# A change to a kernel

A Trainium2 kernel in Tile. Each change is traced through the code before it is run; then its result is given, and at the end why.

## The inputs

From the reference program:

~~~python
D_MODEL = 2048
BATCH = 1
SEQ = 1024
DEPTH = 1
DEC_BATCH = 1
DEC_SEQ = 256
PAST_LEN = 128
GRID_W = 64
NA_HEADS = 8
NA_HEAD_DIM = 128
NA_WIDTH = NA_HEADS * NA_HEAD_DIM
NA_WIN_ROWS = 8
NA_WIN_COLS = 16
ML_HEADS = 4
ML_HEAD_DIM = 256
ML_WIDTH = ML_HEADS * ML_HEAD_DIM
ML_CHUNK = 64
ML_CONV_W = 5
MIX_WIDTH = NA_WIDTH + ML_WIDTH
N_GATE_COLS = 2 * 2 * ML_HEADS
PROJ_COLS = 4 * NA_WIDTH + 5 * ML_WIDTH + N_GATE_COLS
RMS_EPS = 1e-6
kernel_name = 'hymba_na2d_mlstm_bidir_encoder'
_drawn_inputs = setup_inputs
def setup_inputs(seed: int = 0) -> dict:
    key = jax.random.key(seed)
    ks = jax.random.split(key, 12)
    nrm = jax.random.normal
    x_prompt = nrm(ks[0], (BATCH, SEQ, D_MODEL), jnp.float32)
    x_sample = nrm(ks[1], (DEC_BATCH, DEC_SEQ, D_MODEL), jnp.float32)
    ln_w = 1.0 + 0.02 * nrm(ks[2], (DEPTH, D_MODEL), jnp.float32)
    w_in = nrm(ks[3], (DEPTH, D_MODEL, PROJ_COLS), jnp.float32) * (D_MODEL ** -0.5)
    na_rpb = 0.1 * nrm(ks[4], (DEPTH, NA_HEADS, 2 * NA_WIN_ROWS - 1, 2 * NA_WIN_COLS - 1), jnp.float32)
    ml_conv_w = nrm(ks[5], (DEPTH, ML_CONV_W, 2 * ML_WIDTH), jnp.float32) * (ML_CONV_W ** -0.5)
    ml_conv_b = 0.02 * nrm(ks[6], (DEPTH, 2 * ML_WIDTH), jnp.float32)
    ig_b = 0.1 * nrm(ks[7], (DEPTH, 2, 1, ML_HEADS), jnp.float32)
    fg_b = jnp.linspace(3.0, 6.0, ML_HEADS, dtype=jnp.float32)[None, None, None, :] + 0.1 * nrm(ks[8], (DEPTH, 2, 1, ML_HEADS), jnp.float32)
    ml_gate_b = jnp.concatenate([ig_b, fg_b], axis=2)
    ml_norm_w = 1.0 + 0.02 * nrm(ks[9], (DEPTH, ML_WIDTH), jnp.float32)
    w_out = nrm(ks[10], (DEPTH, MIX_WIDTH, D_MODEL), jnp.float32) * (MIX_WIDTH ** -0.5)
    final_norm_w = 1.0 + 0.02 * nrm(ks[11], (D_MODEL,), jnp.float32)
    return {'x_prompt': x_prompt, 'x_sample': x_sample, 'ln_w': ln_w, 'w_in': w_in, 'na_rpb': na_rpb,
            'ml_conv_w': ml_conv_w, 'ml_conv_b': ml_conv_b, 'ml_gate_b': ml_gate_b, 'ml_norm_w': ml_norm_w,
            'w_out': w_out, 'final_norm_w': final_norm_w}
def setup_inputs(seed=0):
    import zlib
    import numpy as np
    out = dict(_drawn_inputs(seed))
    spreads = {}
    factors = {'ln_w': 6.038, 'na_rpb': 7.48, 'ml_conv_b': 8.0, 'ml_norm_w': 8.0, 'final_norm_w': 2.903}
    for name, (base, spread) in spreads.items():
        noise = np.random.default_rng([zlib.crc32(name.encode()), seed]).standard_normal(out[name].shape)
        drawn = base * np.exp(spread * noise) if base else spread * noise
        out[name] = __import__('jax').numpy.asarray(drawn.astype(out[name].dtype))
    for name, factor in factors.items():
        out[name] = (out[name] * factor).astype(out[name].dtype)
    return out
~~~

## The kernel

This version passes the check below. Parts that the changes do not touch are left out, as marked.

~~~python
from contextlib import ExitStack
import concourse.bass as bass
import concourse.tile as tile
from concourse import mybir
from concourse.masks import make_identity
from concourse._compat import with_exitstack
F32 = mybir.dt.float32
F32R = mybir.dt.float32r
AF = mybir.ActivationFunctionType
ALU = mybir.AluOpType
P = 128
D = 2048
KT = D // P
TS = 256
TP = 1024
TT = TS + TP
GA, GB = 768, 512
GSZ, GOF = (GA, GB), (0, GA)
NA_H, ML_H = 8, 4
EPS = 1e-6
NEG = -1.0e30
NCH = 56
# ... lines 23 to 30 stand in the diff
LAG = 2
XFIRST = (0, 1, 8, 9, 2, 3, 10, 11, 4, 5)
QT0, KT0, GT0, QK0, OT0, ZT0 = 0, 8, 16, 24, 40, 48
@with_exitstack
def kernel_body(
# ... lines 36 to 50 left out
):
    nc = tc.nc
    V, S, G, PE, DM = nc.vector, nc.scalar, nc.gpsimd, nc.tensor, nc.sync
    const = ctx.enter_context(tc.tile_pool(name="const", bufs=1))
    dram = ctx.enter_context(tc.tile_pool(name="spill", bufs=1, space=bass.MemoryType.DRAM))
    ps = ctx.enter_context(tc.tile_pool(name="ps", bufs=3, space=bass.MemoryType.PSUM))
    def f(ap):
# ... lines 58 to 71 stand in the diff
    ones = const.tile([P, P], F32, tag="ones", name="ones")
    G.memset(ones, 1.0)
    def tri(t, cm, base, fill_true):
        G.memset(t, fill_true[0])
        G.affine_select(
# ... lines 77 to 81 left out
    G.memset(mhalf, -0.5)
    lnw_sb = const.tile([P, KT], F32, tag="lnw", name="lnw_sb")
    DM.dma_start(lnw_sb, lnw)
    gt = const.tile([P, TT // P, 16], F32, tag="gt", name="gt")
    rcs = [const.tile([P, 6], F32, tag=f"rstdc{g}", name=f"rstdc{g}") for g in range(2)]
    ssq = [const.tile([P, 6, 2], F32, tag=f"ssq{g}", name=f"ssq{g}") for g in range(2)]
    def rsqrt_mean(out, ssum, n, count):
        G.tensor_scalar(out, ssum, 1.0 / count, EPS, op0=ALU.mult, op1=ALU.add)
        G.tensor_tensor(out, out, mhalf[:, :n], op=ALU.pow)
    def x_raw(pool, shape, tag, bufs, g, k):
        raw = pool.tile([P, shape], F32, tag=tag, name=f"xr{g}_{k}", bufs=bufs)[:, : GSZ[g]]
        DM.dma_start(raw, xT[:, k, GOF[g] : GOF[g] + GSZ[g]])
        return raw
    def x_square(g, i):
        t, q = divmod(i, 2)
        r0 = GOF[g] + t * P
        raw = wa.tile([P, 1024], F32, tag="ra", name=f"xq{g}_{i}", bufs=NRA)
        DM.dma_start(raw, xtok[r0 : r0 + P, q * 1024 : (q + 1) * 1024])
        S.activation(raw, raw, AF.Square, accum_out=ssq[g][:, t, q : q + 1])
    def x_rstd(g):
        n = GSZ[g] // P
        rc = rcs[g][:, :n]
        V.tensor_reduce(rc, ssq[g][:, :n], axis=mybir.AxisListType.X, op=ALU.add)
        rsqrt_mean(rc, rc, n, float(D))
    def x_stats(g, dgs):
        rc, rb = rcs[g], rbs[g]
        n = GSZ[g] // P // 2
        for c in range(2):
            b = bank("a", f"rsps{g}_{c}")
            dg = dgs(c)
            for t in range(n):
                ts_ = slice(t * P, (t + 1) * P)
                V.tensor_scalar(
                    dg[:, ts_], ident, rc[:, c * n + t : c * n + t + 1], None, op0=ALU.mult
# ... lines 116 to 121 left out
    def x_split(raw, k, g):
        h, l = x_pair(k, f"x{g}_{k}")
        S.mul(h, raw, lnw_sb[:, k : k + 1])
# ... lines 125 to 128 left out
    def split(hi, lo, src, scale=None):
        if scale is None:
            S.copy(hi, src)
            V.tensor_tensor(lo, src, f(hi), op=ALU.subtract)
        else:
            S.mul(hi, src, scale)
            V.scalar_tensor_tensor(lo, src, scale, f(hi), op0=ALU.mult, op1=ALU.subtract)
# ... lines 136 to 141 stand in the diff
        else:
            V.tensor_tensor(o, src, rb, op=ALU.mult)
    r_ctx, a_ctx = ExitStack(), ExitStack()
    xr = r_ctx.enter_context(tc.tile_pool(name="xr", bufs=1, side="right"))
    xa = a_ctx.enter_context(tc.tile_pool(name="xa", bufs=1))
    wa = a_ctx.enter_context(tc.tile_pool(name="wa", bufs=2))
    xb11, xg = {}, {}
    for kk in range(8):
        xpool = xr if kk < 4 else xa
        xb11[kk] = xpool.tile([P, 2, HALF], F32R, tag=f"xb{kk}", name=f"xb{kk}")
        for g_ in range(3):
            xg[g_, kk] = xpool.tile([P, 2, 2, HALF], F32R, tag=f"xg{g_}_{kk}", name=f"xg{g_}_{kk}")
    rbs = [xa.tile([P, GA], F32, tag="rstdb0", name="rstdb0"), None]
    XSLOT = {2: (0, 0), 3: (0, 1), 6: (1, 0), 5: (1, 1), 4: (2, 0), 7: (2, 1)}
    def xop(i, kk, b_):
        if i == 1:
            return xb11[kk][:, b_]
        g_, c = XSLOT[i]
        return xg[g_, kk][:, b_, c]
    def mm_c(o, w, x, first, last):
        for m, (a_, b_) in enumerate(((0, 0), (0, 1), (1, 0))):
            PE.matmul(o, w(a_), x(b_), start=first and m == 0, stop=last and m == 2)
    def pc(name):
        return wa.tile([P, GA], F32, tag="pc", name=name, bufs=NPC)
    def wsa(name):
        return wa.tile([P, 2, 256], F32R, tag="wsa", name=name, bufs=NWS)
    def first_tiles():
        names = ("pr", "pr", "pr", "a", "a", "a", "a", "a")
        pb = [bank(t, f"fb{j}")[:, :HALF] for j, t in enumerate(names)]
        raw = {}
        def ops(g_, kk):
            if (g_, kk) not in xg:
                xg[g_, kk] = xa.tile([P, 2, 2, HALF], F32R, tag=f"xg{g_}_{kk}", name=f"xg{g_}_{kk}")
# ... lines 175 to 177 left out
        def load(kk, h):
            if kk == 7:
                r = pc(f"xr{kk}_{h}")
            elif h == 0:
                tag = f"xg2_{kk + 4}" if kk < 4 else f"xg1_{kk + 1}"
                t = xa.tile([P, 2, GA], F32, tag=tag, name=f"xr{kk}")
# ... lines 184 to 187 left out
            n = GA if kk else HALF
            for c in range(0, GA, n):
                DM.dma_start(r[:, c : c + n], xT[:, kk + 8 * h, c : c + n])
        def scale(kk, h):
            r = raw[kk, h]
            n = GA if kk else HALF
            for c in range(0, GA, n):
                S.mul(r[:, c : c + n], r[:, c : c + n], lnw_sb[:, kk + 8 * h : kk + 8 * h + 1])
        def sums(kk):
            r0, r1 = raw[kk, 0], raw[kk, 1]
            V.tensor_tensor(r1, r1, r0, op=ALU.subtract)
            V.tensor_tensor(r0[:, HALF:], r0[:, HALF:], r0[:, :HALF], op=ALU.subtract)
            V.tensor_tensor(r0[:, :HALF], r1[:, HALF:], r0[:, :HALF], op=ALU.add)
# ... lines 201 to 204 left out
        for kk in range(8):
            wr = wa.tile([P, 1024], F32, tag="ra", name=f"fr{kk}", bufs=NRA)
# ... lines 207 to 217 left out
            def wsplit(h):
                for g_ in range(2):
                    t = wsa(f"fw{kk}_{h}{g_}")
                    hi, lo = (t[:, z].rearrange("p (j c) -> p j c", j=2) for z in range(2))
                    split_a(hi, lo, wv[:, g_, :, h, :])
                    ws[h, g_] = t
            r0 = raw[kk, 0]
            xb = xb11[kk][:, 0], xb11[kk][:, 1]
            t12 = wa.tile([P, 2, HALF], F32R, tag="pc", name=f"fx{kk}", bufs=NPC)
            if kk:
                scale(kk, 0)
                wsplit(0)
                split_a(*xb, r0[:, :HALF])
                split_a(t12[:, 0], t12[:, 1], r0[:, HALF:])
            else:
                split(*xb, r0[:, :HALF], lnw_sb[:, 0:1])
                wsplit(0)
                split(t12[:, 0], t12[:, 1], r0[:, HALF:], lnw_sb[:, 0:1])
                scale(kk, 0)
            scale(kk, 1)
            wsplit(1)
            split_a(slot(0, kk, 0), slot(0, kk, 1), raw[kk, 1])
            xs = {
                (0, 0): lambda b_: xb11[kk][:, b_], (0, 1): lambda b_: t12[:, b_],
                (1, 0): lambda b_: xop(2, kk, b_), (1, 1): lambda b_: xop(3, kk, b_),
            }
            for h in range(2):
                for j in (0, 2, 4, 6, 1, 3, 5, 7) if kk == 0 else range(8):
                    n, c = j // 2, j % 2
                    mm_c(
                        pb[j], lambda a_: ws[h, n // 2][:, a_, (n % 2) * P : (n % 2 + 1) * P],
# ... lines 249 to 254 left out
        Cn = [pc(f"fo{n}") for n in range(4)]
        for j in range(8):
            o = Cn[j // 2][:, (j % 2) * HALF : (j % 2 + 1) * HALF]
            if j % 2:
                V.tensor_copy(o, pb[j])
            else:
                S.copy(o, pb[j])
        yield
        for kk in range(8 - LAG, 8):
            for i in range(4):
                x_square(0, 4 * (kk - 8 + LAG) + 4 + i)
                if i % 2:
                    yield
            sums(kk)
            yield
        x_rstd(0)
        dgt = pc("xdg0")
# ... lines 272 to 281 stand in the diff
            bias=cb_sb[:, ct : ct + 1], scale=cw_sb[:, ct, 2:3],
        )
        for j in (0, 1, 3, 4):
            a = max(pad - j, 0)
            V.scalar_tensor_tensor(
                dst[:, a:n], src[:, a + j - pad : n + j - pad], cw_sb[:, ct, j : j + 1],
                dst[:, a:n], op0=ALU.mult, op1=ALU.add,
            )
            yield
        S.activation(src[:, :n], dst[:, :n], AF.Tanh, scale=0.5)
        V.scalar_tensor_tensor(
            dst[:, :n], src[:, :n], 1.0, dst[:, :n], op0=ALU.add, op1=ALU.mult
        )
    def finish_a(n1, Cn):
        nm = f"A{n1}"
        for j in range(2):
            if n1 >= NCH:
                break
            if QK0 <= n1 < OT0:
                ct = n1 - QK0 + j
# ... lines 302 to 309 stand in the diff
                    th = pc(f"{nm}th{j}")
                    S.activation(th, Cn[j], AF.Tanh, scale=0.5)
                    V.scalar_tensor_tensor(Cn[j], th, 1.0, Cn[j], op0=ALU.add, op1=ALU.mult)
                DM.dma_start(pT[n1 + j][:, 0:GA], Cn[j])
            yield
        if n1 >= NCH:
            yield
            yield
            for tt in range(GA // P):
# ... lines 319 to 327 stand in the diff
        tags = ("pr", "pr", "pr", "a", "a", "a", "a")
        order = (1, 5, 6, 4, 7, 2, 3)
        bk = {i: bank(t, f"{nm}b{i}")[:, :HALF] for i, t in zip(order, tags)}
        Cn, C = [], []
        def scaled(q):
            out_scaled(C[q], C[q], rbs[0][:, (q % 2) * HALF : (q % 2 + 1) * HALF], n1)
        def plus(q, src, i):
            V.tensor_tensor(C[q], C[src], bk[i], op=ALU.add)
        def fold(i):
            if i == 1:
                S.copy(C[0], bk[1])
            elif i == 6:
                plus(1, 0, 6)
            elif i == 7:
# ... lines 342 to 347 left out
            elif i == 2:
                plus(0, 0, 2)
                scaled(0)
            elif i == 3:
                plus(1, 1, 3)
                scaled(1)
        for r in range(4):
            if r == 2 and hook is not None:
                hook()
            if r == 3:
                Cn += [pc(f"{nm}c{j}") for j in range(2)]
                C += [Cn[q // 2][:, (q % 2) * HALF : (q % 2 + 1) * HALF] for q in range(4)]
            raw = wa.tile([P, 1024], F32, tag="ra", name=f"{nm}r{r}", bufs=NRA)
            DM.dma_start(raw, w_in[n1 // 2, r])
            A = {(j, f_): raw[:, (2 * j + f_) * 256 :][:, :256] for j in range(2) for f_ in range(2)}
            def summed(i, x, y_, op):
                t = wa.tile([P, 256], F32, tag="wt", name=f"{nm}t{r}{i}", bufs=NWT)
                G.tensor_tensor(t, x, y_, op=op)
                return t
            src = {1: A[0, 0], 4: A[1, 1], 2: A[0, 1]}
            for i in order:
                if i == 5:
                    src[5] = summed(5, A[1, 0], A[1, 1], ALU.add)
                elif i == 6:
                    src[6] = summed(6, src[5], A[0, 0], ALU.subtract)
                elif i == 7:
                    src[7] = summed(7, A[0, 0], A[1, 0], ALU.subtract)
                elif i == 3:
                    src[3] = summed(3, A[0, 1], src[6], ALU.subtract)
                t = wsa(f"{nm}s{r}{i}")
                split_a(t[:, 0], t[:, 1], src[i])
                for q in range(2):
                    kk = 2 * r + q
                    mm_c(
                        bk[i], lambda a_: t[:, a_, q * P : (q + 1) * P],
                        lambda b_: xop(i, kk, b_), kk == 0, kk == 7,
# ... lines 384 to 386 left out
                elif i in (5, 4, 2):
                    next(bg, None)
        for _ in bg:
# ... lines 390 to 392 left out
        raw = wa.tile([P, 1024], F32, tag="ra", name="gAw", bufs=NRA)
# ... lines 394 to 399 left out
        for i, src in enumerate((*ab, *ext)):
# ... lines 401 to 421 left out
        for tt in range(GA // P):
# ... lines 423 to 443 left out
    def second_pools():
        r_ctx.close()
        for name, bufs in (("wb", 2), ("xp0", 1)):
            pools.append(ctx.enter_context(tc.tile_pool(name=name, bufs=bufs, side="right")))
    bg = opening
    for i, n1 in enumerate(order):
# ... lines 450 to 457 left out
    for _ in bg:
        pass
    a_ctx.close()
    wb, xp0 = pools
    late = ctx.enter_context(tc.tile_pool(name="late", bufs=1))
    mask_f, mask_b = (
        tri(late.tile([P, P], F32, tag=n, name=n), cm, 0, (0.0, NEG))
# ... lines 465 to 467 left out
    def po(name):
        return wb.tile([P, 520], F32, tag="po", name=name, bufs=NPO)
    def w_piece(src, name):
        raw = wb.tile([P, 1024], F32, tag="wraw", name=f"wr_{name}", bufs=2)
        dst = raw
        if len(src.shape) == 3:
            dst = raw.rearrange("p (j c) -> p j c", j=2)
        DM.dma_start(dst, src)
        return raw
    def w_split(raw, lo_, hi_, name):
        n = hi_ - lo_
        t = wb.tile([P, 2, 544], F32R, tag="wsp", name=f"ws_{name}", bufs=4)
        split(t[:, 0, :n], t[:, 1, :n], raw[:, lo_:hi_])
        return t
    FORTH = ((0, 1), (0, 0), (1, 0))
    def proj_pair(n1, X, late=False):
        pb = [bank("pr", f"pc{n1}_{j}") for j in range(2)]
        for r in range(4):
            raw = w_piece(w_in[n1 // 2, r], f"{n1}_{r}")
            t = [w_split(raw, j * 512, j * 512 + 512, f"{n1}_{r}{j}") for j in range(2)]
            for f_ in range(2):
                for q in range(2):
# ... lines 490 to 492 left out
                    for j, passes in enumerate((FORTH, FORTH[::-1])):
                        for m, (wi, xi) in enumerate(passes):
# ... lines 495 to 499 left out
        for j in range(2):
            o = po(f"pco{n1}_{j}")
            if QK0 <= n1 < OT0:
                ct = n1 - QK0 + j
                DM.dma_start(o[:, 0:4], qb[ct])
                for z in (260, 518):
                    G.memset(o[:, z : z + 2], 0.0)
                out_scaled(
                    o[:, 4:].rearrange("p (s c) -> p s c", s=2)[:, :, :256],
                    pb[j].rearrange("p (s c) -> p s c", s=2),
                    rbs[1].rearrange("p (s c) -> p s c", s=2), n1,
                )
# ... lines 512 to 523 stand in the diff
    def late_gate(n1, k0, X):
        os_ = None
        if k0 >= 8:
            os_ = proj_pair(n1, X, True)
            for o_ in os_:
                S.activation(o_, o_, AF.Tanh, scale=0.5)
            n1 += ZT0 - OT0
        for j, z_ in enumerate(proj_pair(n1, X, True)):
            k = k0 + j
            th = po(f"lt{k}")[:, :GB]
            S.activation(th, z_, AF.Tanh, scale=0.5)
# ... lines 535 to 539 left out
            DM.dma_start(th, mixT[k][:, GA:])
            V.scalar_tensor_tensor(z_, th, sc, z_, op0=ALU.mult, op1=ALU.mult)
            DM.dma_start(mixT[k][:, GA:], z_)
    def proj_v(u, X):
        gates = u == NA_H // 2
        w = 272 if gates else 256
        nt = GB // P
        if gates:
            outs = [bank("a", f"pv{u}_{i}")[:, :w] for i in range(nt)]
        else:
            pb = [bank("pr", f"pv{u}_{i}") for i in range(nt // 2)]
            outs = [pb[t // 2][:, (t % 2) * 256 : (t % 2) * 256 + 256] for t in range(nt)]
        for r in range(4):
            raw = w_piece(w_in[NCH // 2 + u, r], f"v{u}_{r}")
            rawv = raw.rearrange("p (j f q c) -> p f q j c", j=2, f=2, q=2)
            if gates:
                graw = wb.tile([P, 2, 2, 16], F32, tag="wgr", name=f"wg{r}", bufs=2)
# ... lines 557 to 559 left out
            for f_ in range(2):
                t = wb.tile([P, 2, 544], F32R, tag="wsp", name=f"wsv_{u}_{r}_{f_}", bufs=4)
# ... lines 562 to 565 left out
                split(h2, l2, rawv[:, f_])
                if gates:
                    split(t4[:, 0, :, 256:272], t4[:, 1, :, 256:272], graw[:, f_])
                for tt in range(nt):
                    for q in range(2):
                        first, last = r + f_ + q == 0, r == 3 and f_ == 1 and q == 1
                        xh, xl = X.get(8 * f_ + 2 * r + q)
                        for m, (xs, wi) in enumerate(((xh, 0), (xh, 1), (xl, 0))):
                            PE.matmul(
                                outs[tt],
                                xs[:, tt * P : (tt + 1) * P],
                                t[:, wi, q * w : (q + 1) * w],
                                start=first and m == 0 and (gates or tt % 2 == 0),
                                stop=last and m == 2 and (gates or tt % 2 == 1),
# ... lines 580 to 589 stand in the diff
                    op0=ALU.mult, op1=ALU.add,
                )
    att_ctx = ExitStack()
    ap = att_ctx.enter_context(tc.tile_pool(name="att", bufs=2))
    def hf(name):
        return ap.tile([P, 4 * VP], F32R, tag="hf", name=name, bufs=8)
    def mid(name, n=512, dt=F32):
        return ap.tile([P, 512], dt, tag="mid", name=name, bufs=6)[:, :n]
    def sml(name, n=256, dt=F32):
        return ap.tile([P, 260], dt, tag="sml", name=name, bufs=6)[:, :n]
    def na_tile(tag, shape, name, bufs, dt=F32):
        return ap.tile(shape, dt, tag=tag, name=name, bufs=bufs)
    def na_softmax(nm, qs, ks, nkeys, h, boff):
        b = bank("a", f"{nm}s")
        for i, (a_, b_) in enumerate(((0, 0), (0, 1), (1, 0))):
            PE.matmul(b[:, :nkeys], qs(a_), ks(b_), start=i == 0, stop=i == 2)
        bt = na_tile("nbt", [P, NAK], f"{nm}bt", 2)[:, :nkeys]
        DM.dma_start(bt, rpb_tab[h, :, boff : boff + nkeys])
        st = na_tile("nst", [P, NAK], f"{nm}st", 3)[:, :nkeys]
        sm = na_tile("sm", [P, 4], f"{nm}sm", 4)
# ... lines 610 to 612 left out
        S.activation(st, st, AF.Exp, bias=sm[:, 0:1], scale=-1.0, accum_out=sm[:, 2:3])
        V.reciprocal(sm[:, 3:4], sm[:, 2:3])
        S.mul(st, st, sm[:, 3:4])
        return st
    def na_transpose(nm, st, order, dst):
        b = bank("a", f"{nm}t")
        n = len(order)
        for i, c in enumerate(order):
            PE.transpose(b[:, i * P : (i + 1) * P], st[:, c * P : (c + 1) * P], ident)
        bv = b[:, : n * P].rearrange("p (k q) -> p k q", q=P)
        S.copy(dst[0], bv)
        V.tensor_tensor(dst[1], bv, f(dst[0]), op=ALU.subtract)
# ... lines 625 to 642 stand in the diff
                lambda b_: qk[:, 2 + b_, :], TS, h, BIAS_S + t * TS,
            )
            for t in range(2)
        ]
        yield
        pt = na_tile("npt", [P, 2, 768], f"{nm}pt", 1, F32R)
        for t in range(2):
            na_transpose(
                f"{nm}_{t}", st[t], (0, 1),
                [
                    pt[:, z, :512].rearrange("p (s q) -> p s q", s=2)[:, :, t * P : (t + 1) * P]
                    for z in range(2)
                ],
            )
        yield
        b = bank("a", f"{nm}o")
# ... lines 659 to 665 stand in the diff
        S.copy(o, b[:, :TS])
        DM.dma_start(mixT[h][:, TP:], o)
        yield
    def na_prompt(h):
        nm = f"nap{h}"
        hd = {}
# ... lines 672 to 689 stand in the diff
            yield
        def block(c4):
# ... lines 692 to 714 stand in the diff
                    f"{n2}_{rh}", st[rh], ((1, 2, 0), (0, 1, 2))[rh],
                    [
                        pt[:, z].rearrange("p (s r q) -> p s r q", r=2, q=P)[:, :, rh, :]
                        for z in range(2)
                    ],
                )
            yield
            b = bank("a", f"{n2}o")
            b2 = b.rearrange("p (z c) -> p z c", z=2)
# ... lines 724 to 730 stand in the diff
            osum = na_tile("nst", [P, NAK], f"{n2}os", 3)[:, :256]
            S.copy(osum, b[:, 256:])
# ... lines 733 to 745 stand in the diff
            V.tensor_tensor(osum, osum, b[:, :256], op=ALU.add)
            ov = hd["o"].rearrange("p (r c) -> p r c", c=64)
            bv = osum.rearrange("p (r c) -> p r c", c=16)
            cs = slice(c4 * 16, c4 * 16 + 16)
            ng = GA // 64
            V.scalar_tensor_tensor(
                ov[:, :ng, cs], bv[:, :ng], 0.5, ov[:, :ng, cs], op0=ALU.mult, op1=ALU.mult
            )
            S.copy(ov[:, ng:, cs], bv[:, ng:])
            if c4 == 3:
                DM.dma_start(mixT[h][:, :TP], hd["o"])
            yield
        yield setup()
        for c4 in range(4):
            yield block(c4)
    def ml_tris():
        t = mid("tris")
        return [
            tri(t[:, i * P : (i + 1) * P], cm, base, (1.0, 0.0))
            for i, (cm, base) in enumerate(((-1, 0), (1, 0), (1, -1), (-1, -1)))
        ]
    def ml_gates(sq, tris):
        nt, t0 = (2, 8) if sq == "s" else (8, 0)
        T = nt * P
        nm = f"mg{sq}"
        ig = gt[:, t0 : t0 + nt, 0:8]
        fg = gt[:, t0 : t0 + nt, 8:16]
# ... lines 773 to 775 left out
        tmp = mid(f"{nm}tmp")
# ... lines 777 to 782 left out
        S.activation(e, e, AF.Exp, scale=-1.0)
        S.activation(e, e, AF.Ln, bias=1.0)
# ... lines 785 to 789 left out
        for i, m in enumerate((*tris, ones)):
# ... lines 791 to 800 left out
        rfi, rma = ([f(hf(f"{nm}r{w_}{i}"))[0:8, :TP] for i in range(2)] for w_ in "im")
        for r_, (w_, src) in enumerate((("f", lf), ("i", ig))):
            r = rfi[r_]
            for c in range(0, nt, 4):
                b = bank("a", f"{nm}{w_}{c}")
# ... lines 806 to 827 left out
        S.activation(em, mc, AF.Exp, scale=-1.0)
# ... lines 829 to 842 left out
        F, B = slice(0, 4), slice(4, 8)
# ... lines 844 to 847 left out
        for i, (base, cm, dst) in enumerate(((1 - P, 1, mL), (0, -1, mF))):
            sel = mid(f"{nm}sel{i}", P)
            G.memset(sel, 1.0)
            G.affine_select(
# ... lines 852 to 855 left out
            V.tensor_copy(dst, b[:, i * n8 : (i + 1) * n8].rearrange("p (t c) -> p t c", c=8))
        V.tensor_copy(ei, a1)
        V.tensor_copy(w, bo)
        G.memset(so, 0.0)
        def add(dst, x, y_, op=ALU.add):
            V.tensor_tensor(dst, x, y_, op=op)
        nc_ = nt // 2
        for J in range(nc_):
# ... lines 864 to 881 left out
        for t in (ei, w, so):
            S.activation(t, t, AF.Exp)
        V.tensor_scalar(w, w, 0.5 / 16.0, None, op0=ALU.mult)
        return em, bd, bo, ei, w, so
    def ml_units(sq, h, gates):
        T, off = (TS, TP) if sq == "s" else (TP, 0)
        nc_ = T // 256
        nm = f"ml{sq}{h}"
        em, bd, bo, ei, w, so = gates
        def load_c(name, base, J):
            cv = mid(f"{name}cv", 512).rearrange("p (a c) -> p a c", a=2)
            c0 = off + J * 256
# ... lines 894 to 908 stand in the diff
                PE.matmul(o, lhs(a_), rhs(b_), start=first and m == 0, stop=last and m == 2)
        def kvt(name, tag="kvf", bufs=4):
            t = ap.tile([P, 516], F32, tag=tag, name=name, bufs=bufs)
            return t.rearrange("p (t c) -> p t c", c=VW)
        def c_split(name, src):
            t = hf(name).rearrange("p (h t c) -> p h t c", h=2, c=VP)[:, :, :, :VW]
            split(t[:, 0], t[:, 1], src)
# ... lines 916 to 918 left out
        def state_unit(J):
            n1 = f"{nm}a{J}"
            cv = load_c(n1, 8 + 2 * h, J)
            vt = load_v(n1, J, hf(f"{n1}v"))
            yield
            if J == nc_ - 1:
                hold["C"] = kvt(f"{nm}Cb")
            Cm = hold["C"]
            tb = bank("a", f"{n1}tb")
            for st in range(2):
                for dt in range(2):
                    PE.transpose(
                        tb[:, st * 256 + dt * P : st * 256 + (dt + 1) * P],
                        cv[:, dt, st * P : (st + 1) * P], ident,
                    )
            for d in range(2):
                if J == (nc_ - 1, 0)[d]:
                    continue
                hc = d * 4 + h
                kw = hf(f"{n1}w{d}")[:, :1024].rearrange("p (h t c) -> p h t c", h=2, c=256)
                if d == 0:
                    kvf[J] = kvt(f"{n1}kf")
                for st in range(2):
                    src, sc = tb[:, st * 256 : (st + 1) * 256], w[:, 2 * J + st, hc : hc + 1]
                    split(kw[:, 0, st, :], kw[:, 1, st, :], src, sc)
                for dt in range(2):
                    b = bank("a", f"{n1}kv{d}{dt}")
                    for st in range(2):
                        mm3(
                            b[:, :VW], lambda a_: kw[:, a_, st, dt * P : (dt + 1) * P],
                            lambda b_: vt[:, b_, st, :], st == 0, st == 1,
                        )
                    if d == 0:
                        S.copy(kvf[J][:, dt, :], b[:, :VW])
                    elif J == nc_ - 1:
                        S.copy(Cm[:, dt, :], b[:, :VW])
# ... lines 955 to 958 left out
                        )
                if d == 1:
                    Cb[J - 1] = kvt(f"{n1}C", "cb", 3)
                    S.copy(Cb[J - 1], Cm)
            yield
# ... lines 964 to 976 stand in the diff
            dm = mid(f"{n2}dm", 512).rearrange("p (a c) -> p a c", a=2)
            for d, mk in enumerate((mask_f, mask_b)):
                for e in range(2):
                    es = slice(e * P, (e + 1) * P)
                    G.tensor_tensor(dm[:, d, es], al[:, d, es], mk, op=ALU.add)
            yield
            pp = {}
            for st in range(2):
                i = 2 * J + st
                sb = bank("a", f"{n2}s{st}")
                for dt in range(2):
                    mm3(
                        sb[:, :256], lambda a_: kk[:, a_, dt, st * P : (st + 1) * P],
                        lambda b_: qt[:, b_, dt, :], dt == 0, dt == 1,
                    )
                for d in range(2):
# ... lines 993 to 995 left out
                    dd = sml(f"{n2}d{st}{d}", n)
                    ds = slice(st * P, (st + 1) * P)
                    S.activation(
# ... lines 999 to 1001 left out
                    if st == d:
                        os_ = slice((1 - st) * P, (2 - st) * P)
                        S.activation(
# ... lines 1005 to 1007 left out
                    ph = (mid if st == d else sml)(f"{n2}p{st}{d}", 2 * n, F32R)
                    ph = ph.rearrange("p (h c) -> p h c", h=2)
                    split(ph[:, 0], ph[:, 1], dd)
                    for e in range(lo_ // P, hi_ // P):
                        pp[d, e, st] = ph[:, :, e * P - lo_ : (e + 1) * P - lo_]
            if J > 0:
# ... lines 1014 to 1018 left out
                Cf = c_split(f"{n2}Cf", kvf[J - 1])
            if J in Cb:
                Cr = c_split(f"{n2}Cb", Cb[J])
            yield
            acc = {}
            for d in range(2):
                hc = d * 4 + h
                inter = J != (0, nc_ - 1)[d]
                for e in range(2):
                    if inter:
                        C = Cf if d == 0 else Cr
                        b = bank("a", f"{n2}in{d}{e}")
                        for dt in range(2):
                            mm3(
                                b[:, :VW], lambda a_: qt[:, a_, dt, e * P : (e + 1) * P],
                                lambda b_: C[:, b_, dt, :], dt == 0, dt == 1,
# ... lines 1035 to 1081 left out
            for et in range(2):
                ch = 2 * h + et
# ... lines 1084 to 1102 left out
        for J in range(nc_):
# ... lines 1104 to 1141 left out
    for ch in range(0, 8, 2):
# ... lines 1143 to 1147 left out
    TH, NT = TT // 2, TT // P // 2
# ... lines 1149 to 1167 left out
        raw = po(f"wb_{name}")[:, :512]
# ... lines 1169 to 1186 left out
        nm = f"{p}_{i}_{kk}"
        n0, n1 = 2 * p, 2 * p + 1
# ... lines 1189 to 1217 left out
    def y_add(p, q, tt, bk, op=ALU.add):
        V.tensor_tensor(Y[p, q, tt], Y[p, q, tt], bk, op=op)
    def y_init(p, q):
        th, nh = divmod(q, 2)
        for tt in range(NT):
            y_ = Y[p, q, tt] = xslot(q * NT + tt, f"y{p}_{q}_{tt}")
            r0 = (th * NT + tt) * P
# ... lines 1225 to 1229 left out
        S.activation(jk, Y[p, q, tt], AF.Square, accum_out=ss[t][:, c : c + 1])
# ... lines 1231 to 1258 left out
        held = []
# ... lines 1260 to 1267 left out
        for kk in range(8):
# ... lines 1269 to 1289 left out
        for tt in range(NT):
# ... lines 1291 to 1293 left out
    slots = iter(("aaaaa" "ppp") * 8)
# ... lines 1295 to 1299 left out
    for p in range(2):
# ... lines 1301 to 1323 left out
        ch = p_banks(p, 2)
        product(p, 1, ch, True, reads(ch, (0, ALU.add), done=0 if p == 0 else None))
        y_init(p, 2)
        product(p, 6, ch, False, reads(ch, (1, ALU.add)))
        product(p, 7, ch, False, reads(ch, (2, ALU.add), (3, ALU.add), done=3))
# ... lines 1329 to 1334 left out
def _layout(inputs):
# ... lines 1336 to 1338 left out
    xT = np.ascontiguousarray(x.reshape(TT, KT, P).transpose(2, 1, 0))
# ... lines 1340 to 1342 left out
    for name, n in (("q", 1024), ("k", 1024), ("v", 1024), ("g", 1024), ("qk", 2048),
# ... lines 1344 to 1346 left out
    ch = np.concatenate([cols[n] for n in ("q", "k", "g", "qk", "mo", "mz", "v", "mv")], axis=1)
    nb = NCH + 2 * NU
    w_in = np.ascontiguousarray(
        ch.reshape(2, 4, 2, P, nb // 2, 2, P).transpose(4, 1, 3, 5, 0, 2, 6).reshape(nb // 2, 4, P, 1024)
    )
    gorder = [d * 8 + w_ * 4 + h for w_ in range(2) for d in range(2) for h in range(4)]
# ... lines 1353 to 1360 left out
    def table(qr, qc, kr, kc, rows):
        wr = min(8, rows)
        rs = np.clip(qr - wr // 2, 0, rows - wr)[:, None]
        cs = np.clip(qc - 8, 0, 48)[:, None]
        ok = (kr >= rs) & (kr < rs + wr) & (kc >= cs) & (kc < cs + 16)
        ro = np.clip(kr - qr[:, None] + 7, 0, 14)
# ... lines 1367 to 1374 stand in the diff
    tabs += [table(2 * t + i // 64, i % 64, kk // 64, kk % 64, 4) for t in range(2)]
    tab = np.concatenate(tabs, axis=2)
    tab = np.ascontiguousarray(tab.astype(rpb.dtype))
    return {
        "xT": xT,
# ... lines 1380 to 1391 left out
def kernel(**inputs):
# ... lines 1393 to 1406 left out
    args.append(nc.dram_tensor("out_0_dram", (TT, D), F32, kind="ExternalOutput").ap())
# ... lines 1408 to 1411 left out
    return yy[:TP].reshape(1, TP, D), yy[TP:].reshape(1, TS, D)
~~~

## The check

Each version is built for the chip and then run in the instruction-level simulator with its race detector on. The run must end, and the outputs must be finite and agree with the reference within bounds. A version can fail by a data race, a semaphore race, a deadlock, NaN or inf, wrong values, a read of memory that it has not written, or a refusal by the build. The simulator fills memory that was never written with NaN and refuses most reads of bytes that still belong to an earlier tile. Tile gives a tile its slot at its first write; tiles of one tag take their slots in the order in which the code first writes them, while other ready work may be reordered; a deadlock over slots is found when the kernel is built. The race detector takes semaphore waits and drains, with what follows from them, as order. Queue order serves between TensorE's matmuls and transposes, except in the row-tile case below; on another engine it does not order a compute instruction's write after an earlier compute instruction's read, whatever the distance. It also counts as data races, when nothing orders them, two engines on one PSUM bank and 32-partition quadrant, reads included; two matmuls from different row tiles of one tiling mode into one bank and quadrant; and two Pool instructions in which different Q7 cores both read or both write the same 16 partitions, the cores being counted from each operand's start partition. A wait on an engine's compute instruction covers its earlier compute instructions. Most reads of SBUF or PSUM bytes last written under another tensor's name are refused, padding included.

## Change 1, to the kernel above

~~~diff
--- before.py
+++ after.py
@@ -23,8 +23,9 @@
 HALF = GA // 2
 NU = 8
 VW, VP = 258, 272
-NRA, NWS, NWT, NPC, NPO = 3, 8, 4, 5, 6
+NRA, NWS, NWT, NPC, NPO = 3, 9, 4, 5, 6
 NAK = 384
+NV = 3
 KC0 = (0, 8, 24, 32)
 BKIND = (0, 1, 1, 2)
 BIAS_S = 6 * NAK
@@ -58,14 +59,17 @@
         return ap.bitcast(F32)
     def bank(tag, name):
         return ps.tile([P, 512], F32, tag=tag, name=name, bufs=3 if tag == "pr" else 5)
-    pT = [dram.tile([P, TT], F32, tag=f"pT{n}", name=f"pT{n}") for n in range(NCH)]
-    vD = [dram.tile([TT, 256], F32, tag=f"vD{u}", name=f"vD{u}") for u in range(NU)]
+    pT = {n: dram.tile([P, TT], F32, tag=f"pT{n}", name=f"pT{n}") for n in range(GT0, NCH)}
+    qS = [dram.tile([P, 2, TT], F32, tag=f"qS{h}", name=f"qS{h}") for h in range(NA_H)]
+    kS = [dram.tile([P, 2, TT], F32, tag=f"kS{h}", name=f"kS{h}") for h in range(NA_H)]
+    vS = {u: dram.tile([TT, 512], F32, tag=f"vS{u}", name=f"vS{u}") for u in range(NU)}
+    cS = [dram.tile([P, 2, 2, TT], F32, tag=f"cS{i}", name=f"cS{i}") for i in range(2 * ML_H)]
     mixT = [dram.tile([P, TT], F32, tag=f"mx{k}", name=f"mx{k}") for k in range(KT)]
     aD = {
         s: dram.tile([ML_H, T // 256, 2, 256], F32, tag=f"aD{s}", name=f"aD{s}")
         for s, T in (("s", TS), ("p", TP))
     }
-    cD = [dram.tile([P, TT], F32, tag=f"cD{n}", name=f"cD{n}") for n in range(16)]
+    cD = {n: dram.tile([P, TT], F32, tag=f"cD{n}", name=f"cD{n}") for n in range(8, 16)}
     qb = [dram.tile([P, 4], F32, tag=f"qb{n}", name=f"qb{n}") for n in range(16)]
     ident = const.tile([P, P], F32, tag="ident", name="ident")
     make_identity(nc, ident)
@@ -136,6 +140,69 @@
     def split_a(hi, lo, src):
         S.copy(hi, src)
         V.tensor_tensor(lo, src, f(hi), op=ALU.subtract)
+    def q_view(ap):
+        return ap.rearrange("p (b r c) -> p r b c", b=4, c=16)
+    def q_rows(ap):
+        return ap.rearrange("p (r b c) -> p r b c", b=4, c=16)
+    def k_view(ap):
+        return ap.rearrange("p (m c r) -> p m r c", c=64, r=4)
+    def k_rows(ap):
+        return ap.rearrange("p (m r c) -> p m r c", r=4, c=64)
+    def store_q(n, tiles, parts):
+        for c0, w, row in parts:
+            for z, t in enumerate(tiles):
+                if row is None:
+                    DM.dma_start(qS[n][:, z, TP:], t[:, c0 : c0 + w])
+                    continue
+                dst = qS[n][:, z, row // 8 * 512 : row // 8 * 512 + 512]
+                o = row % 8 * 16
+                DM.dma_start(
+                    dst.rearrange("p (b x) -> p b x", b=4)[:, :, o : o + w // 4],
+                    t[:, c0 : c0 + w].rearrange("p (b x) -> p b x", b=4),
+                )
+    def store_qk(n, C, new, parts):
+        hi, lo = new(F32R), new(F32)
+        for c0, w, row in parts:
+            cs = slice(c0, c0 + w)
+            if row is None:
+                split(hi[:, cs], lo[:, cs], C[:, cs])
+            elif n < KT0:
+                split(q_view(hi[:, cs]), q_view(lo[:, cs]), q_rows(C[:, cs]))
+            else:
+                split(k_view(hi[:, cs]), k_view(lo[:, cs]), k_rows(C[:, cs]))
+        if n < KT0:
+            store_q(n, (f(hi), lo), parts)
+            return
+        w = sum(w for _, w, _ in parts)
+        t0 = 0 if w == GA else GA
+        for z, t in enumerate((f(hi), lo)):
+            DM.dma_start(kS[n - KT0][:, z, t0 : t0 + w], t[:, :w])
+    PARTS_A = ((0, 512, 0), (512, 256, 8))
+    PARTS_B = ((0, 256, 12), (256, 256, None))
+    def store_v(u, t0, o, src, scale=None):
+        if u >= NA_H // 2:
+            hi, lo = o[:, 0], o[:, 1]
+        else:
+            hi, lo = (o.rearrange("p a (j d) -> p (a j) d", j=2).rearrange(
+                "p (j z) d -> p z j d", z=2)[:, z] for z in range(2))
+            src = src.rearrange("p (j d) -> p j d", j=2)
+        split(hi, lo, src, scale)
+        flat = f(o).rearrange("p a d -> p (a d)")
+        if u >= NA_H // 2 or t0 >= TP:
+            DM.dma_start(vS[u][t0 : t0 + P], flat)
+            return
+        dst = vS[u][t0 // 256 * 256 : t0 // 256 * 256 + 256].rearrange("(c r) x -> r c x", r=4)
+        for r in range(2):
+            DM.dma_start(dst[t0 % 256 // 64 + r], flat[64 * r : 64 * r + 64])
+    def store_conv(ct, cv, hi, lo, spans):
+        h, a = divmod(ct % 8, 2)
+        n = max(b_ for _, b_, _ in spans)
+        split(hi[:, :n], lo[:, :n], cv[:, :n], 0.5 if ct < 8 else 0.5 / 16.0)
+        for a_, b_, t0 in spans:
+            for z, t in enumerate((f(hi), lo)):
+                DM.dma_start(cS[ct // 8 * ML_H + h][:, z, a, t0 : t0 + b_ - a_], t[:, a_:b_])
+            if ct >= 8:
+                DM.dma_start(cD[ct][:, t0 : t0 + b_ - a_], cv[:, a_:b_])
     def out_scaled(o, src, rb, n):
         if n < KT0:
             V.scalar_tensor_tensor(o, src, float(P) ** -0.5, rb, op0=ALU.mult, op1=ALU.mult)
@@ -272,10 +339,14 @@
         x_stats(0, lambda c: dgt[:, c * HALF : (c + 1) * HALF])
         yield
         for n in range(4):
+            t = pc(f"fs{n}")
             out_scaled(Cn[n], Cn[n], rbs[0], n)
-            DM.dma_start(pT[n][:, 0:GA], Cn[n])
-            if n % 2:
-                yield
+            for c0, w, _ in PARTS_A:
+                S.copy(q_view(t[:, c0 : c0 + w]), q_rows(Cn[n][:, c0 : c0 + w]))
+            hi = Cn[n].bitcast(F32R)
+            split(hi, t, t)
+            store_q(n, (f(hi), t), PARTS_A)
+            yield
     def conv_taps(dst, src, ct, n, pad):
         S.activation(
             dst[:, :n], src[:, 2 - pad : 2 - pad + n], AF.Identity,
@@ -302,8 +373,17 @@
                 DM.dma_start(qb[ct], Cn[j][:, GA - 4 :])
                 cv = pc(f"{nm}cv{j}")
                 yield from conv_taps(cv, Cn[j], ct, GA - 2, 2)
-                DM.dma_start(cD[ct][:, : GA - 2], cv[:, : GA - 2])
+                hi = wa.tile([P, GA], F32R, tag="pc", name=f"{nm}ch{j}", bufs=NPC)
+                store_conv(ct, cv, hi, Cn[j], ((0, GA - 2, 0),))
             else:
+                if n1 < GT0:
+                    store_qk(
+                        n1 + j, Cn[j],
+                        lambda dt: wa.tile([P, GA], dt, tag="pc", name=f"{nm}s{j}_{dt}", bufs=NPC),
+                        PARTS_A,
+                    )
+                    yield
+                    continue
                 if OT0 <= n1 < ZT0:
                     S.activation(Cn[j], Cn[j], AF.Tanh, scale=0.5)
                 elif n1 >= GT0:
@@ -319,9 +399,7 @@
                 b = bank("a", f"{nm}v{tt}")
                 for j in range(2):
                     PE.transpose(b[:, j * P : (j + 1) * P], Cn[j][:, tt * P : (tt + 1) * P], ident)
-                o = wa.tile([P, 256], F32, tag="vo", name=f"{nm}vo{tt}", bufs=2)
-                S.copy(o, b[:, :256])
-                DM.dma_start(vD[(n1 - NCH) // 2][tt * P : (tt + 1) * P, :], o)
+                store_v((n1 - NCH) // 2, tt * P, wsa(f"{nm}vo{tt}"), b[:, :256])
                 yield
     def pair_a(n1, bg=iter(()), hook=None):
         nm = f"A{n1}"
@@ -512,12 +590,18 @@
                 cv = po(f"pcv{n1}_{j}")
                 for _ in conv_taps(cv, o, ct, 516, 0):
                     pass
-                DM.dma_start(cD[ct][:, GA - 2 : TP], cv[:, 0:258])
-                DM.dma_start(cD[ct][:, TP:], cv[:, 260:516])
+                hi = wb.tile([P, 520], F32R, tag="po", name=f"pch{ct}", bufs=NPO)
+                store_conv(ct, cv, hi, o, ((0, 258, GA - 2), (260, 516, TP)))
                 continue
             o = o[:, :GB]
             out_scaled(o, pb[j], rbs[1], n1)
-            if not late:
+            if n1 < GT0:
+                store_qk(
+                    n1 + j, o,
+                    lambda dt: wb.tile([P, 520], dt, tag="po", name=f"ps{n1}_{j}_{dt}", bufs=NPO),
+                    PARTS_B,
+                )
+            elif not late:
                 DM.dma_start(pT[n1 + j][:, GA:], o)
             out.append(o)
         return out
@@ -580,10 +664,9 @@
                             )
         rc = rcs[1]
         for tt in range(nt):
-            o = wb.tile([P, 256], F32, tag="vo", name=f"vo{u}_{tt}", bufs=2)
-            S.mul(o, outs[tt][:, :256], rc[:, tt : tt + 1])
-            r0 = GA + tt * P
-            DM.dma_start(vD[u][r0 : r0 + P, :], o)
+            o = wb.tile([P, 520], F32R, tag="po", name=f"vo{u}_{tt}", bufs=NPO)
+            o = o[:, :512].rearrange("p (a d) -> p a d", a=2)
+            store_v(u, GA + tt * P, o, outs[tt][:, :256], rc[:, tt : tt + 1])
             if gates:
                 V.scalar_tensor_tensor(
                     gt[:, GA // P + tt, :], outs[tt][:, 256:272], rc[:, tt : tt + 1], gb_sb,
@@ -625,18 +708,14 @@
     def na_sample(h):
         nm = f"nas{h}"
         qk = na_tile("nqk", [P, 4, TP], f"{nm}qk", 1, F32R)[:, :, :TS]
-        for i, src in enumerate((pT[QT0 + h], pT[KT0 + h])):
-            raw = na_tile("nraw", [P, 512], f"{nm}r{i}", 2)[:, :TS]
-            DM.dma_start(raw, src[:, TP:])
-            split(qk[:, 2 * i], qk[:, 2 * i + 1], raw)
+        for i, src in enumerate((qS[h], kS[h])):
+            G.dma_start(qk[:, 2 * i : 2 * i + 2], src[:, :, TP:])
         yield
-        v = na_tile("nv", [P, 2, 512], f"{nm}v", 2, F32R)
-        raw = na_tile("nraw", [P, 512], f"{nm}rv", 2)[:, :TS]
-        DM.dma_start(
-            raw.rearrange("p (t c) -> p t c", c=P),
-            vD[h // 2][TP:, (h % 2) * P : (h % 2 + 1) * P].rearrange("(t p) c -> p t c", p=P),
+        v = na_tile("nv", [P, 4, 2, P], f"{nm}v", NV, F32R)
+        G.dma_start(
+            v[:, :2].rearrange("p t z d -> p t (z d)"),
+            vS[h // 2][TP:, (h % 2) * 256 : (h % 2 + 1) * 256].rearrange("(t p) x -> p t x", p=P),
         )
-        split(v[:, 0, :TS], v[:, 1, :TS], raw)
         st = [
             na_softmax(
                 f"{nm}_{t}", lambda a_: qk[:, a_, t * P : (t + 1) * P],
@@ -659,7 +738,7 @@
         for c in range(2):
             for i, (a_, b_) in enumerate(((0, 0), (0, 1), (1, 0))):
                 PE.matmul(
-                    b[:, :TS], v[:, a_, c * P : (c + 1) * P], pt[:, b_, c * TS : (c + 1) * TS],
+                    b[:, :TS], v[:, c, a_], pt[:, b_, c * TS : (c + 1) * TS],
                     start=c == 0 and i == 0, stop=c == 1 and i == 2,
                 )
         o = na_tile("nst", [P, NAK], f"{nm}ot", 3)[:, :TS]
@@ -672,18 +751,8 @@
         def setup():
             t = na_tile("nqk", [P, 4, TP], f"{nm}qk", 1, F32R)
             q, k = ([t[:, 2 * i + z] for z in range(2)] for i in range(2))
-            for half in range(2):
-                cs = slice(half * 512, half * 512 + 512)
-                for w_, t, src in (("q", q, pT[QT0 + h]), ("k", k, pT[KT0 + h])):
-                    raw = na_tile("nraw", [P, 512], f"{nm}{w_}r{half}", 2)
-                    DM.dma_start(raw, src[:, cs])
-                    if w_ == "q":
-                        d = [
-                            x_[:, cs].rearrange("p (b r c) -> p r b c", b=4, c=16) for x_ in t
-                        ]
-                        split(*d, raw.rearrange("p (r b c) -> p r b c", b=4, c=16))
-                    else:
-                        split(t[0][:, cs], t[1][:, cs], raw)
+            G.dma_start(t[:, 0:2], qS[h][:, :, :TP])
+            G.dma_start(t[:, 2:4], kS[h][:, :, :TP])
             o = na_tile("not", [P, TP], f"{nm}o", 1)
             DM.dma_start(o[:, :GA], pT[GT0 + h][:, :GA])
             hd["q"], hd["k"], hd["o"] = q, k, o
@@ -692,23 +761,23 @@
             q, k = hd["q"], hd["k"]
             n2 = f"{nm}_{c4}"
             kc = KC0[c4]
-            kv = [x_.rearrange("p (r c) -> p r c", c=64) for x_ in k]
-            v = na_tile("nv", [P, 2, 512], f"{n2}v", 2, F32R)
-            raw = na_tile("nraw", [P, 512], f"{n2}vr", 2)
-            vs = vD[h // 2][:TP, (h % 2) * P : (h % 2 + 1) * P].rearrange("(r c) d -> r c d", c=64)
-            for m in range(4):
-                DM.dma_start(raw[:, m * P : (m + 1) * P], vs[4 * m : 4 * m + 4, kc : kc + 32, :])
+            kv = [x_.rearrange("p (m x) -> p m x", m=4) for x_ in k]
+            v = na_tile("nv", [P, 4, 2, P], f"{n2}v", NV, F32R)
+            vs = vS[h // 2][:TP, (h % 2) * 256 : (h % 2 + 1) * 256]
+            G.dma_start(
+                v.rearrange("p m z d -> p m (z d)"),
+                vs.rearrange("(m y) x -> y m x", m=4)[4 * kc : 4 * kc + P],
+            )
             st = [
                 na_softmax(
                     f"{n2}_{rh}",
                     lambda a_: q[a_][:, rh * 512 + c4 * P : rh * 512 + (c4 + 1) * P],
-                    lambda b_: kv[b_][:, 4 * rh : 4 * rh + 12, kc : kc + 32],
+                    lambda b_: kv[b_][:, rh : rh + 3, 4 * kc : 4 * kc + P],
                     NAK, h, (BKIND[c4] * 2 + rh) * NAK,
                 )
                 for rh in range(2)
             ]
             yield
-            split(v[:, 0], v[:, 1], raw)
             pt = na_tile("npt", [P, 2, 768], f"{n2}pt", 1, F32R)
             for rh in range(2):
                 na_transpose(
@@ -724,7 +793,7 @@
             ends = ((0, 0), (P, 3))
             for o, m in ends:
                 PE.matmul(
-                    b2[:, :, o : o + P], v[:, 0, m * P : (m + 1) * P],
+                    b2[:, :, o : o + P], v[:, m, 0],
                     pt[:, :, 512 + o : 512 + o + P], start=m == 0, stop=False,
                     skip_group_check=True,
                 )
@@ -733,13 +802,13 @@
             for j, m in enumerate((1, 2)):
                 for a_, b_ in ((0, 0), (0, 1), (1, 0)):
                     PE.matmul(
-                        b[:, :256], v[:, a_, m * P : (m + 1) * P],
+                        b[:, :256], v[:, m, a_],
                         pt[:, b_, j * 256 : (j + 1) * 256], start=False, stop=False,
                         skip_group_check=True,
                     )
             for o, m in ends:
                 PE.matmul(
-                    b[:, o : o + P], v[:, 1, m * P : (m + 1) * P],
+                    b[:, o : o + P], v[:, m, 1],
                     pt[:, 0, 512 + o : 512 + o + P], start=False, stop=m == 3,
                     skip_group_check=True,
                 )
@@ -894,15 +963,27 @@
             for dt in range(2):
                 DM.dma_start(cv[:, dt, :], cD[base + dt][:, c0 : c0 + 256])
             return cv
+        def load_s(name, i, J):
+            t = hf(name)[:, :1024].rearrange("p (h a c) -> p h a c", h=2, c=256)
+            c0 = off + J * 256
+            G.dma_start(
+                t.rearrange("p h a c -> p (h a) c"),
+                cS[i].rearrange("p h a c -> p (h a) c")[:, :, c0 : c0 + 256],
+            )
+            return t
         def load_v(name, J, dst):
-            raw = mid(f"{name}vr", 512).rearrange("p (t c) -> p t c", c=256)
             r0 = off + J * 256
-            DM.dma_start(raw, vD[4 + h][r0 : r0 + 256, :].rearrange("(t p) c -> p t c", p=P))
             vt = dst.rearrange("p (h t c) -> p h t c", h=2, c=VP)[:, :, :, :VW]
             G.memset(f(vt[:, 0, :, 256:257]), 1.0)
             G.memset(f(vt[:, 0, :, 257:258]), 0.0)
             G.memset(f(vt[:, 1, :, 256:258]), 0.0)
-            split(vt[:, 0, :, 0:256], vt[:, 1, :, 0:256], raw)
+            for z in range(2):
+                G.dma_start(
+                    vt[:, z, :, 0:256],
+                    vS[4 + h][r0 : r0 + 256, z * 256 : (z + 1) * 256].rearrange(
+                        "(t p) c -> p t c", p=P
+                    ),
+                )
             return vt
         def mm3(o, lhs, rhs, first, last):
             for m, (a_, b_) in enumerate(((0, 0), (0, 1), (1, 0))):
@@ -964,13 +1045,9 @@
         def out_unit(J):
             n2 = f"{nm}_{J}"
             c0 = off + J * 256
-            ck = load_c(f"{n2}k", 8 + 2 * h, J)
-            kk = hf(f"{n2}k")[:, :1024].rearrange("p (h a c) -> p h a c", h=2, c=256)
-            split(kk[:, 0], kk[:, 1], ck, 0.5 / 16.0)
+            kk = load_s(f"{n2}k", ML_H + h, J)
             vt = load_v(n2, J, hf(f"{n2}v"))
-            cq = load_c(f"{n2}q", 2 * h, J)
-            qt = hf(f"{n2}q")[:, :1024].rearrange("p (h a c) -> p h a c", h=2, c=256)
-            split(qt[:, 0], qt[:, 1], cq, 0.5)
+            qt = load_s(f"{n2}q", h, J)
             al = mid(f"{n2}al", 512)
             DM.dma_start(al, aD[sq][h, J].rearrange("b c -> (b c)").partition_broadcast(P))
             al = al.rearrange("p (b c) -> p b c", b=2)
@@ -1367,8 +1444,9 @@
         co = np.clip(kc - qc[:, None] + 15, 0, 30)
         return np.where(ok[None], rpb[:, ro, co], np.float32(NEG))
     kk = np.arange(NAK)
+    kr, kc = kk // P * 4 + kk % 4, kk % P // 4
     tabs = [
-        table(8 * rh + i // 16, 16 * b + i % 16, 4 * rh + kk // 32, KC0[b] + kk % 32, 16)
+        table(8 * rh + i // 16, 16 * b + i % 16, 4 * rh + kr, KC0[b] + kc, 16)
         for b in (0, 1, 3) for rh in range(2)
     ]
     kk = np.arange(TS)
~~~

### Trace

1. Hunks in order.
 - Constants: NWS 8→9, new NV=3.
 - DRAM: `pT` becomes a dict for 16..55; new `qS`, `kS`, `vS`, `cS`; `vD` goes; `cD` keeps 8..15.
 - New helpers: views, `store_q`, `store_qk`, `store_v`, `store_conv`.
 - `first_tiles`: new `fs{n}` tiles on tag "pc", a yield per n.
 - `finish_a`: conv and Q/K pairs take extra "pc" tiles; V uses "wsa" instead of "vo".
 - `proj_pair`, `proj_v`: extra "po" tiles.
 - `na_sample`, `na_prompt`: loads by `G.dma_start` into F32R, keys in (m, c, r) order, `nv` shaped [P,4,2,P].
 - ML: `load_s`, `load_v` from split spills.
 - Host `table`: key order changed.

2. Are the new DMAs legal? `G.dma_start(qk[...], src[:, :, TP:])` goes from F32 to F32R. The Trainium skill's DMA page says a float32r destination always casts and a cast must be issued from GpSimd. Every F32R load printed is on `G`. Stores go the other way through `f(hi)`, a bitcast, so F32 to F32 on sync is plain. The low half is stored as unrounded F32 and the loading cast makes it F32R.

3. Q layout. A-part (0,512,0): `q_view` gives 8 rows as (b, r, c); the destination is columns 0:512, o=0, 128 per b, hence full. Part (512,256,8): destination 512:1024, o=0, 64 per b, rows 8..11. B-part (0,256,12): o=4·16=64, columns 64..128 of each b, rows 12..15. Part (256,256,None) fills TP:1280. All 1280 columns are written once. The reader uses `rh * 512 + c4 * P`, the same order as the old permuted split.

4. K layout. `k_view` puts (m, r, c) at m·256+c·4+r. A writes m=0,1 and 2 (0:768); B has w=512, t0=768, giving m=3 and the plain sample. The reader takes `kv[b_][:, rh : rh + 3, 4 * kc : 4 * kc + P]`: row blocks rh..rh+2, columns kc..kc+31, 384 keys. The last case is kc=32: 128..256, inside 256. The table has `kr = kk // P * 4 + kk % 4` and column `kk % P // 4`; for kk=133 that is row 5, column 1, while the operand has m=1, offset 5, so c=1, r=1 and row 5. Equal. The sample table keeps plain order, as does its K.

5. V layout. For u<4, `o` views as [j][z][d], so head j owns 256 columns of z,d. Tile t0=128: block 0, r=2,3, `flat[0:64]` to rows c·4+2, `flat[64:128]` to c·4+3. For t0=768 from `proj_v`: block 768, r=0,1; t0=896 gives r=2,3; t0≥1024 is stored plainly. The block reads `"(m y) x -> y m x"` at 4kc..4kc+128, so partition y is c·4+r for every m, matching a transposed 128-key chunk. `v[:, m, a_]` then replaces the old chunk slice exactly. The sample writes only `v[:, :2]` and reads `v[:, c, a_]` with c<2.

6. Conv spill. ct=5: h=2, a=1, cS[2], scale 0.5; ct=13: cS[6], 0.5/16. `load_s(..., ML_H + h, J)` and `load_s(..., h, J)` match, with the scales formerly applied at the load. A covers 0..766; B covers 766..1024 and 1024..1280. In B, n=516 and `conv_taps(cv, o, ct, 516, 0)` writes all 516 columns, so the gap 258..259 is written. `state_unit` still reads unscaled `cD[8+2h..]`, which ct≥8 stores.

7. Can "pc" deadlock in `first_tiles`? At x_stats `fo0..3` plus `xdg0` fill five slots; `fs0` waits only for `xdg0`. The risk is the next pair's `c0,c1` being first written before too many `fo` are finished. The visible `next(bg, None)` calls are three per r, nine in r=0..2. With the opening already at its first yield (`xop(1)` needs its `xb11`), six nexts serve the squares and sums, the seventh the stats, the eighth fs0, the ninth fs1. Then `fo2, fo3, c0, c1` leave one slot for `fs2`; its stores free two slots for `fs3`. The per-n `yield` is what makes this fit. The lines that start the opening are left out, but `pb` takes all eight banks, so pair_a's `bk` could not hold banks beside it.

8. Later "pc" use. A Q/K pair: c0,c1,hi,lo is four; at j=1, c1 with hi1,lo1 while older ones drain is at most five. A conv pair has 4+1+4 yields before the last split, so the tail may run after the next `c0',c1'`: c1, cv1, c0', c1' and `ch1` make exactly five, and c0, cv0, `ch0` depend on nothing later. No cycle follows.

9. In-place work. `split(hi, t, t)` with `hi = Cn[n].bitcast(F32R)`: the S copy into Cn reads `t`, which the permuting S copies wrote, so the read-after-write wait covers their reads of Cn as well. V subtracts into `t` at equal addresses and needs `hi` first. In `store_conv`, `lo` overwrites Cn after the qb DMA and the taps; the same tile names are used, hence ordered by Tile's tracking.

10. Could PSUM collide in `proj_v`? Two tt share a bank when not gates, and now ScalarE `S.mul` of tt=1 may meet VectorE's subtract of tt=0. Both touch one PSUM tile, and Tile's bank-level dependency serializes two engines on one bank of a tensor. Each V instruction has one PSUM input only.

11. Space. "wsa" gains 2 KiB, the first pool's "vo" loses 2·1 KiB. In att, `nraw` loses 2·2 KiB and `nv` gains one 4 KiB slot. Second-phase "vo" also goes. No growth. "po": o, hi, lo twice is six, and each trio finishes by itself.

12. Stale names: the printed `pT` uses are ≥16 (`GT0 + h`, the `finish_a` else branch past `n1 < GT0`). `late_gate` passes `True` only for gate columns. Uses in omitted lines cannot be seen.

13. Weighing: no wrong layout, gap or cycle appears. The riskiest access is the F32R load of `kS` with its reordered keys, closed by `kr, kc = kk // P * 4 + kk % 4, kk % P // 4`; the next is the tight "pc" count, closed by the per-n yield. The forecast is a pass, with slot deadlock as the residual risk.

Verdict before the run: it passes the check (chance of passing: 80 in 100).

### Result

The version passed the check.

## Why change 1 passed

A near version deadlocked:

~~~text
DeadlockException: Deadlock detected!
Tile fs0_dt.float32_1183 (needed by I-1185, InstTensorTensor from kernel.py::136) is waiting for a slot of tag 'pc' of pool 'wa' (bufs=5); all of that tag's slots are held by fo0_909, fo1_910, fo2_911, fo3_912, fs0_dt.float32r_1182.
Tile gAw_1676 (needed by I-1696, InstTensorTensor from kernel.py::460) is waiting for a slot of tag 'ra' of pool 'wa' (bufs=3); all of that tag's slots are held by A6r1_1443, A6r2_1516, A6r3_1591.
Tile A6b1_1343 (needed by I-1355, InstMatmult from kernel.py::207) is waiting for a slot of tag 'pr' of pool 'ps' (bufs=3); all of that tag's slots are held by A4b1_930, A4b5_931, A4b6_932.
[cut]
~~~

From that version to this one (the hunks that bear on the fault; 13 others are left out):

~~~diff
--- before.py
+++ after.py
@@ -141,35 +141,58 @@
         S.copy(hi, src)
         V.tensor_tensor(lo, src, f(hi), op=ALU.subtract)
-    def perm(ap):
+    def q_view(ap):
         return ap.rearrange("p (b r c) -> p r b c", b=4, c=16)
+    def q_rows(ap):
+        return ap.rearrange("p (r b c) -> p r b c", b=4, c=16)
+    def k_view(ap):
+        return ap.rearrange("p (m c r) -> p m r c", c=64, r=4)
+    def k_rows(ap):
+        return ap.rearrange("p (m r c) -> p m r c", r=4, c=64)
+    def store_q(n, tiles, parts):
+        for c0, w, row in parts:
+            for z, t in enumerate(tiles):
+                if row is None:
+                    DM.dma_start(qS[n][:, z, TP:], t[:, c0 : c0 + w])
+                    continue
+                dst = qS[n][:, z, row // 8 * 512 : row // 8 * 512 + 512]
+                o = row % 8 * 16
+                DM.dma_start(
+                    dst.rearrange("p (b x) -> p b x", b=4)[:, :, o : o + w // 4],
+                    t[:, c0 : c0 + w].rearrange("p (b x) -> p b x", b=4),
+                )
     def store_qk(n, C, new, parts):
-        hi = new(F32R)
-        h = n - KT0
-        if h < 0:
-            lo = new(F32)
-            for c0, w, row in parts:
-                cs = slice(c0, c0 + w)
-                if row is None:
-                    split(hi[:, cs], lo[:, cs], C[:, cs])
-                    for z, t in enumerate((f(hi), lo)):
-                        DM.dma_start(qS[n][:, z, TP:], t[:, cs])
-                    continue
-                split(perm(hi[:, cs]), perm(lo[:, cs]), C[:, cs].rearrange("p (r b c) -> p r b c", b=4, c=16))
-                r0 = row % 8
-                d0 = row // 8 * 512
-                for z, t in enumerate((f(hi), lo)):
-                    dst = qS[n][:, z, d0 : d0 + 512].rearrange("p (b x) -> p b x", b=4)
-                    DM.dma_start(
-                        dst[:, :, r0 * 16 : r0 * 16 + w // 4],
-                        t[:, cs].rearrange("p (b x) -> p b x", b=4),
-                    )
+        hi, lo = new(F32R), new(F32)
+        for c0, w, row in parts:
+            cs = slice(c0, c0 + w)
+            if row is None:
+                split(hi[:, cs], lo[:, cs], C[:, cs])
+            elif n < KT0:
+                split(q_view(hi[:, cs]), q_view(lo[:, cs]), q_rows(C[:, cs]))
+            else:
+                split(k_view(hi[:, cs]), k_view(lo[:, cs]), k_rows(C[:, cs]))
+        if n < KT0:
+            store_q(n, (f(hi), lo), parts)
             return
-        n_ = sum(w for _, w, _ in parts)
-        split(hi[:, :n_], C[:, :n_], C[:, :n_])
-        t0 = 0 if n_ == GA else GA
-        for z, t in enumerate((f(hi), C)):
-            DM.dma_start(kS[h][:, z, t0 : t0 + n_], t[:, :n_])
+        w = sum(w for _, w, _ in parts)
+        t0 = 0 if w == GA else GA
+        for z, t in enumerate((f(hi), lo)):
+            DM.dma_start(kS[n - KT0][:, z, t0 : t0 + w], t[:, :w])
     PARTS_A = ((0, 512, 0), (512, 256, 8))
     PARTS_B = ((0, 256, 12), (256, 256, None))
+    def store_v(u, t0, o, src, scale=None):
+        if u >= NA_H // 2:
+            hi, lo = o[:, 0], o[:, 1]
+        else:
+            hi, lo = (o.rearrange("p a (j d) -> p (a j) d", j=2).rearrange(
+                "p (j z) d -> p z j d", z=2)[:, z] for z in range(2))
+            src = src.rearrange("p (j d) -> p j d", j=2)
+        split(hi, lo, src, scale)
+        flat = f(o).rearrange("p a d -> p (a d)")
+        if u >= NA_H // 2 or t0 >= TP:
+            DM.dma_start(vS[u][t0 : t0 + P], flat)
+            return
+        dst = vS[u][t0 // 256 * 256 : t0 // 256 * 256 + 256].rearrange("(c r) x -> r c x", r=4)
+        for r in range(2):
+            DM.dma_start(dst[t0 % 256 // 64 + r], flat[64 * r : 64 * r + 64])
     def store_conv(ct, cv, hi, lo, spans):
         h, a = divmod(ct % 8, 2)
@@ -317,6 +340,11 @@
         yield
         for n in range(4):
+            t = pc(f"fs{n}")
             out_scaled(Cn[n], Cn[n], rbs[0], n)
-            store_qk(n, Cn[n], lambda dt: wa.tile([P, GA], dt, tag="pc", name=f"fs{n}_{dt}", bufs=NPC), PARTS_A)
+            for c0, w, _ in PARTS_A:
+                S.copy(q_view(t[:, c0 : c0 + w]), q_rows(Cn[n][:, c0 : c0 + w]))
+            hi = Cn[n].bitcast(F32R)
+            split(hi, t, t)
+            store_q(n, (f(hi), t), PARTS_A)
             yield
     def conv_taps(dst, src, ct, n, pad):
~~~

The tightest place is tag "pc" at the end of `first_tiles`. NPC is 5 and `fo0` to `fo3` stay live, so one slot is left once `xdg0` is released.

Each trip now takes one new tile, `t = pc(f"fs{n}")`. The scaled Q is copied into it in permuted order. Then `hi = Cn[n].bitcast(F32R)` reuses the `fo` tile for the high half, and `split(hi, t, t)` leaves the low half in `t`. At n=0 that is 4+1=5 tiles, and the stores free two slots. The overwrite of `Cn[n]` is ordered because its source `t` was written by the copies that read `Cn[n]`.

The near version called `store_qk` here. For n < KT0 that takes `hi = new(F32R)` and `lo = new(F32)`: 4+2=6 tiles. The message names this: `fs0_dt.float32_1183`, needed by the tensor-tensor subtract, waits while `fo0` to `fo3` and `fs0_dt.float32r_1182` hold all five. `fo0` cannot be released before that `lo` is written, because the split still reads it. The later "ra" and "pr" waits are likely the pile-up behind it.

The rule is in the message: a tile waits for a slot of its tag. Tile found the deadlock at build.

On a chip. No chip run of this version is shown, and a pass in the simulator leaves that open.

The trace in hindsight. Step 7 decided it with "At x_stats `fo0..3` plus `xdg0` fill five slots", and its one `fs` tile per trip is the right count.

Its reason is false: "The per-n `yield` is what makes this fit". The near version has the same yield after each n and deadlocks at n=0. What fits is one new tile with the high half in place, 4+1=5 against 4+2=6. Step 13 repeats it: "closed by the per-n yield" is false likewise. Step 9 saw the in-place split but only as an ordering matter. Step 2's "The low half is stored as unrounded F32" is false for V: `store_v` splits into an F32R tile and stores both halves through `f(o)`, so that low half is already F32R when it is stored; the verdict does not turn on it.

Step 7's count of nexts rests on a guessed start of the opening and on left-out lines of `pair_a`; step 12 leaves unseen `pT` uses open. The pass settles both doubts for the simulator.

To carry over. When a change adds scratch tiles to a tag whose slots are mostly held by live results, count the live tiles plus every new tile needed before the first release; splitting in place can save the one slot that decides it.
